# A change to a kernel

A Trainium2 kernel in raw Bass. Each change is traced through the code before it is run; then its result is given, and at the end why.

## The inputs

From the reference program:

~~~python
D_MODEL = 1024
BATCH = 1
SEQ = 1024
DEPTH = 2
DEC_BATCH = 1
DEC_SEQ = 32
PAST_LEN = 512
CHUNK = 64
QBLOCK = 128
HEAD_DIM = 64
ROPE_THETA = 10000.0
EPS = 1e-6
NEG = -1e30
A_HEADS = 4
A_KV_HEADS = 2
A_GROUP = A_HEADS // A_KV_HEADS
WINDOW = 128
B_HEADS = 4
B_SUB = HEAD_DIM // 2
C_HEADS = 4
C_NOPE = 64
C_ROPE = 32
C_QK = C_NOPE + C_ROPE
C_V = 64
C_Q_RANK = 256
C_KV_RANK = 128
M_HEADS = 4
N_MEM = 256
D_FF = 2816
CONV_W = 3
MIX_WIDTH = A_HEADS * HEAD_DIM + B_HEADS * HEAD_DIM + C_HEADS * C_V + M_HEADS * HEAD_DIM
IN_SIZES = (A_HEADS * HEAD_DIM, A_KV_HEADS * HEAD_DIM, A_KV_HEADS * HEAD_DIM,
            2 * B_HEADS * B_SUB, 2 * B_HEADS * B_SUB, B_HEADS * HEAD_DIM,
            C_Q_RANK, C_KV_RANK, C_ROPE, M_HEADS * HEAD_DIM)
IN_COLS = sum(IN_SIZES)
kernel_name = "hybrid_stream_encoder_step"
~~~

The reference program's inputs, by name, type and shape:

~~~text
x_prompt: float32 [1, 1024, 1024]
x_sample: float32 [1, 32, 1024]
cache_a_k: float32 [2, 1, 128, 2, 64]
cache_a_v: float32 [2, 1, 128, 2, 64]
cache_b_k: float32 [2, 1, 512, 8, 32]
cache_b_v: float32 [2, 1, 512, 4, 64]
cache_c_kv: float32 [2, 1, 512, 128]
cache_c_pe: float32 [2, 1, 512, 32]
cache_mem_k: float32 [2, 1, 256, 4, 64]
cache_mem_v: float32 [2, 1, 256, 4, 64]
state_conv: float32 [2, 1, 2, 5632]
mem_prompt: float32 [1, 256, 1024]
norm1_g: float32 [2, 1024]
w_in: float32 [2, 1024, 1952]
a_qn_g: float32 [2, 64]
a_kn_g: float32 [2, 64]
a_sinks: float32 [2, 4]
b_qn_g: float32 [2, 32]
b_kn_g: float32 [2, 32]
b_lambda: float32 [2, 4, 32]
b_subln_g: float32 [2, 64]
c_cq_g: float32 [2, 256]
c_ckv_g: float32 [2, 128]
c_wuq: float32 [2, 256, 384]
c_wukv: float32 [2, 128, 512]
c_qn_g: float32 [2, 96]
c_kn_g: float32 [2, 96]
m_norm_g: float32 [2, 1024]
m_wkv: float32 [2, 1024, 512]
m_qn_g: float32 [2, 64]
m_kn_g: float32 [2, 64]
w_o: float32 [2, 1024, 1024]
norm2_g: float32 [2, 1024]
f_win: float32 [2, 1024, 5632]
f_conv_w: float32 [2, 3, 5632]
f_conv_b: float32 [2, 5632]
f_wout: float32 [2, 2816, 1024]
~~~

## The kernel

This version passes the check below. Parts that the changes do not touch are left out, as marked.

~~~python
import concourse.bass as bass
from concourse import mybir
F32 = mybir.dt.float32
F32R = mybir.dt.float32r
ALU = mybir.AluOpType
ACT = mybir.ActivationFunctionType
AX = mybir.AxisListType
P = 128
DEPTH, D, SEQ, DEC, PAST = 2, 1024, 1024, 32, 512
KC = D // P
T = SEQ + DEC
PT_TILES = SEQ // P
TILES = PT_TILES + 1
# ... lines 14 to 24 left out
def build_program(nc, I, O, consts):
# ... lines 26 to 29 left out
    R_X = R_H + 2 * KC * T * 4
    R_Q = R_X + KC * T * 4
    R_V = R_Q + KC * T * 4
    R_W = R_V + 13 * 256 * 4
# ... lines 34 to 38 left out
        def take(self, name, shape, dtype=F32):
            n = 4
            for s in shape[1:]:
                n *= s
            names[0] += 1
            t = nc_alloc(f"{name}_{names[0]}", list(shape), dtype, offset=self.at)
            self.at += (n + 31) // 32 * 32
            assert self.at <= self.end, (name, self.at - self.end)
            return t
# ... lines 48 to 50 left out
        def take(self, name, shape, dtype=F32):
            n = 4
            for s in shape[1:]:
                n *= s
            for r in self.regions:
                if r.at + (n + 31) // 32 * 32 <= r.end:
                    return r.take(name, shape, dtype)
            raise AssertionError(name)
# ... lines 59 to 62 left out
    rope = rc.take("rope", [P, TILES, ROPE_COLS])
# ... lines 64 to 70 left out
    cpe_all = rc.take("cpe_all", [P, TILES, 32])
    conv_st = rc.take("conv_st", [P, 2, 2, 2 * FC])
    e_tok = rc.take("e_tok", [P, TILES])
    r_tok = rc.take("r_tok", [P, TILES])
# ... lines 75 to 77 left out
    x_t = Region(R_X, R_Q).take("x_t", [P, KC, T])
# ... lines 79 to 82 left out
    ak_hi = Region(R_X, R_Q).take("ak_hi", [P, 1, SEQ + P + DEC], F32R)
    ak_lo = Region(R_X + 4 * (SEQ + P + DEC), R_Q).take("ak_lo", [P, 1, SEQ + P + DEC], F32R)
# ... lines 85 to 88 left out
    sumsq = Region(R_V, R_W).take("sumsq", [P, T])
# ... lines 90 to 96 left out
    kb_s = Region(R_W + 24576, R_END).take("kb_s", [P, 8, PAST + DEC], F32R)
    kc_s = Region(R_W2, R_END).take("kc_s", [P, 8, PAST + DEC], F32R)
    ps = nc.alloc_psum_tensor("ps", [P, 8, 512], F32)
# ... lines 100 to 103 left out
    def sem(name):
        all_sems.append(nc.alloc_semaphore(name))
        return all_sems[-1]
    class S:
# ... lines 108 to 112 left out
        data_loaded0 = sem("data_loaded0")
        data_loaded1 = sem("data_loaded1")
        out0 = sem("out0")
        out1 = sem("out1")
        out2 = sem("out2")
        out3 = sem("out3")
# ... lines 119 to 122 left out
        sq_done = sem("sq_done")
# ... lines 124 to 127 left out
        loads_done = sem("loads_done")
        gain_scaled = sem("gain_scaled")
        fin_done = sem("fin_done")
        tr_low = sem("tr_low")
# ... lines 132 to 134 left out
        tr_done = sem("tr_done")
        tr_copied = sem("tr_copied")
# ... lines 137 to 181 left out
        act_hi = sem("act_hi")
        act_lo = sem("act_lo")
        down_done = sem("down_done")
        x_added = sem("x_added")
        st_saved = sem("st_saved")
        st_in = sem("st_in")
        x_ready = sem("x_ready")
        x_sq = sem("x_sq")
        h_ready = sem("h_ready")
    sem_range = range(all_sems[0].num, all_sems[-1].num + 1)
    assert len(sem_range) == len(all_sems)
    def end_of_block():
        nc.all_engine_barrier(sems_to_clear=sem_range)
    def chain(eng, sem):
        count = [0]
        def link(ins):
            count[0] += 1
            ins.then_inc(sem, 1)
            eng.wait_ge(sem, count[0])
        return link
    def tile_rows(t):
        return P if t < PT_TILES else DEC
    def setup():
# ... lines 205 to 211 stand in the diff
                pool.memset(ident[:, :], 0.0).then_inc(S.pool_step, 1)
                pool.wait_ge(S.pool_step, 1)
                pool.affine_select(out=ident[:, :], in_=ident[:, :], compare_op=ALU.not_equal, fill=1.0, base=0,
# ... lines 215 to 233 stand in the diff
                                            ident[0:r, 0:r])
                    last.then_inc(S.tr_done, 1)
# ... lines 236 to 249 stand in the diff
                dve.memset(eps_c[:, :], EPS)
                dve.memset(head_mean_w[:, :], 0.0).then_inc(S.dve_step, 1)
# ... lines 252 to 258 stand in the diff
            dve.wait_ge(S.sq_done, k + 1)
            if k == 0:
                dve.tensor_copy(sumsq[:, :], sq[:, 0, :]).then_inc(S.x_sq, 1)
            else:
                dve.wait_ge(S.x_sq, k)
                dve.tensor_tensor(sumsq[:, :], sumsq[:, :], sq[:, k % 2, :], ALU.add).then_inc(S.x_sq, 1)
    class FirstNorm:
        NROW = (112, 88, 89)
        MEAN_STEP = 32
        def __init__(self, layer):
# ... lines 269 to 278 left out
            self.mem = w.take("mem", [P, 2, D])
            self.mem_sq = w.take("mem_sq", [P, D])
# ... lines 281 to 284 left out
            self.roots = w.take("roots", [P, TILES])
            self.mem_t = Region(R_V + 4 * T, R_W).take("mem_t", [P, KC, NMEM])
        def sync(self, sp, weights, gains):
# ... lines 288 to 299 left out
            sp.dma_start(x_spill, x_t[:, :, :].rearrange("p k t -> p (k t)")).then_inc(S.x_spilled, 16)
        def sync_rest(self, sp):
# ... lines 302 to 305 left out
            for dst, src in [
# ... lines 307 to 313 left out
            ]:
                sp.dma_start(dst, src).then_inc(S.rest_loaded, 16)
# ... lines 316 to 324 left out
        def tensor(self, pe):
            for t in range(TILES):
                r = tile_rows(t)
                last = pe.matmul(ps[0:r, 3, self.MEAN_STEP * t:self.MEAN_STEP * (t + 1)], sumsq[:, t * P:t * P + r],
# ... lines 329 to 351 left out
        def high(self, act, k):
            act.mul(h_hi[:, k, :], x_t[:, k, :], self.gain_cols[:, k:k + 1]).then_inc(S.norm_hi, 1)
        def low(self, dve, k):
            dve.wait_ge(S.norm_hi, k + 1)
            dve.scalar_tensor_tensor(h_lo[:, k, :], x_t[:, k, :], self.gain_cols[:, k:k + 1],
                                     h_hi[:, k, :].bitcast(F32), ALU.mult, ALU.subtract).then_inc(S.norm_lo, 1)
        def scalar(self, act, split_part):
            act.wait_ge(S.norm_mean, 1)
            for r, t0, t1 in ((P, 0, PT_TILES), (DEC, PT_TILES, TILES)):
                act.activation(self.roots[0:r, t0:t1], self.means(r, t0, t1), ACT.Sqrt, bias=eps_c[0:r, 0:1]).then_inc(S.norm_root, 1)
            act.wait_ge(S.gain_turned, 1)
            act.copy(self.gain_cols[:, :], ps[:, 7, 0:8]).then_inc(S.gain_copied, 1)
# ... lines 364 to 369 left out
            act.copy(cols[:, 0, 0:self.NROW[0]], ps[:, 2, 0:self.NROW[0]]).then_inc(S.cols_copied, 1)
            act.wait_ge(S.cols_copied, 1)
        def scalar_mem(self, act, n):
            if n == 0:
                act.wait_ge(S.mem_loaded, 16)
                for t in range(2):
                    if t:
                        act.wait_ge(S.mem_squared, t)
                    act.activation(self.mem_sq[:, :], self.mem[:, t, :], ACT.Square, accum_out=self.mss[:, t:t + 1]).then_inc(S.mem_squared, 1)
                act.wait_ge(S.mem_squared, 2)
                act.activation(self.mrt[:, :], self.mss[:, :], ACT.Sqrt, scale=1.0 / D, bias=eps_c[:, 0:1]).then_inc(S.mem_root, 1)
# ... lines 381 to 384 left out
        def scalar_rest(self, act):
            for n in (1, 2):
                act.wait_ge(S.cols_turned, n + 1)
                act.copy(cols[:, n, 0:self.NROW[n]], ps[:, (2, 2, 3)[n], 0:self.NROW[n]]).then_inc(S.cols_copied, 1)
# ... lines 389 to 391 left out
        def vector(self, dve, split_part):
            dve.wait_ge(S.norm_root, 2)
            for r, t0, t1 in ((P, 0, PT_TILES), (DEC, PT_TILES, TILES)):
                dve.tensor_scalar(e_tok[0:r, t0:t1], self.means(r, t0, t1), EPS, EPS, ALU.add, ALU.mult).then_inc(S.norm_eps, 1)
            for r, t0, t1 in ((P, 0, PT_TILES), (DEC, PT_TILES, TILES)):
# ... lines 397 to 402 left out
        def vector_mem(self, dve):
            dve.wait_ge(S.mem_root, 1)
            dve.reciprocal(self.mri[:, :], self.mrt[:, :]).then_inc(S.mem_inv, 1)
            dve.tensor_scalar(self.e_mem[:, :], self.mss[:, :], 1.0 / D, EPS, ALU.mult, ALU.add).then_inc(S.mem_eps, 1)
            dve.wait_ge(S.mem_eps, 1)
            dve.tensor_scalar(self.e_mem[:, :], self.e_mem[:, :], EPS, None, ALU.mult).then_inc(S.mem_eps, 1)
        def vector_rest(self, dve, link):
# ... lines 410 to 414 left out
            dve.tensor_reduce(self.lsum[:, :], self.lprod[:, :, :], AX.X, ALU.add).then_inc(S.lam_summed, 1)
# ... lines 416 to 455 left out
    def pieces_stage(layer, pieces, start, loads=(), late_loads=(), norm=None, order=None, over_results=None, results_size=0,
# ... lines 457 to 473 left out
        sq = w.take("sq", [P, e_n])
# ... lines 475 to 558 left out
        def wait_bank(eng, x):
            g = max(q for q in range(NG) if tr_n[q] <= x and tr_n[q + 1] > x)
            if G[g][0].after:
                eng.wait_ge(S.tr_low, a_i[g] + 1)
            else:
                eng.wait_ge(S.tr_copied, x + 1)
# ... lines 565 to 578 left out
        def first_high(act, kk):
            act.wait_ge(w_sem[kk], 16)
            act.copy(w_hi[:, 2 * kk:2 * kk + 2, :], w_raw[:, 2 * kk:2 * kk + 2, :]).then_inc(S.hi_done, 1)
# ... lines 582 to 585 left out
        if True:
            def sync(sp):
# ... lines 588 to 599 left out
                for to, src in loads:
                    sp.dma_start(to, src).then_inc(S.loads_done, 16)
                n_v = 0
                for g, (p, s) in enumerate(G):
                    t0, nt, r = p.steps[s]
                    if p in w_pieces and s == 0:
# ... lines 606 to 608 left out
                        elif late_loads:
                            sp.wait_ge(S.lo_done, 4 * len(w_pieces))
                            for to, src in late_loads:
                                sp.dma_start(to, src).then_inc(S.data_loaded0, 16)
# ... lines 613 to 630 left out
                if n_loads:
                    sp.wait_ge(S.loads_done, n_loads)
            if True:
                def multiply(pe, g):
# ... lines 635 to 641 left out
                    if p.w_col is None and s == 0:
                        pe.wait_ge(S.loads_done, n_loads)
                        if late_loads:
                            n_late = 16 * len(late_loads)
                            if g > first_of[id(w_pieces[-1])]:
                                pe.wait_ge(S.data_loaded0, n_late)
                    if p.placed:
                        q, qs = p.placed(s)
                        pe.wait_ge(S.tr_copied, tr_n[at[id(q), qs] + 1])
# ... lines 651 to 680 left out
            def tensor(pe):
                def turn(g):
                    p, s = G[g]
                    t0, nt, r = p.steps[s]
                    if turned(g):
# ... lines 686 to 689 left out
                        elif s == 0:
                            pe.wait_ge(S.data_loaded0, 16 * len(late_loads))
                    for n, (j, b, m) in enumerate(turned(g)):
# ... lines 693 to 710 left out
                        last.then_inc(S.tr_done, 1)
# ... lines 712 to 731 left out
            def scalar(act):
                def split(p):
                    n = w_pieces.index(p)
                    for kk in range(4):
                        act.wait_ge(w_sem[kk], 16 * (n + 1))
                        act.copy(w_hi[:, 2 * kk:2 * kk + 2, :], stage[:, kk, :, :]).then_inc(S.hi_done, 1)
                if norm:
                    def split_part(kk):
                        act.wait_ge(w_sem[kk], 16)
                        act.copy(w_hi[:, 2 * kk:2 * kk + 2, :], stage[:, kk, :, :]).then_inc(S.hi_done, 1)
# ... lines 742 to 744 left out
                def take(g):
                    p, s = G[g]
                    if not p.computed:
                        return
                    t0, nt, r = p.steps[s]
                    n = n_i[g]
                    act.wait_ge(S.z_done, z_i[g] + 1)
                    if p.normed and n >= 2:
                        act.wait_ge(S.res_done, n - 1)
                    if p.v_out is None and p.cached is None and s == 0 and p.w_col is None:
                        act.wait_ge(S.loads_done, n_loads)
                        if late_loads and g > first_of[id(w_pieces[-1])]:
                            act.wait_ge(S.data_loaded0, 16 * len(late_loads))
                    bank = ps[0:r, z_bank + z_i[g] % 2, 0:nt * p.zw].rearrange("p (t c) -> p t c", c=p.zw)
                    zv = zs[0:r, n % 2, 0:nt * p.zsw].rearrange("p (t c) -> p t c", c=p.zsw) if p.normed else None
                    for to, src, *by_token in p.copies(t0, nt, r, bank, zv):
                        if by_token:
                            for j in range(nt):
                                last = act.mul(to[:, j], src[:, j], by_token[0][0:r, t0 + j:t0 + j + 1])
                        else:
                            last = act.copy(to, src)
                    last.then_inc(S.z_copied, 1)
                    if g in split_after:
                        split(split_after[g])
                    if not p.normed:
                        return
                    act.wait_ge(S.z_copied, z_i[g] + 1)
                    if p.rope_first or p.shared is not None:
                        act.wait_ge(S.pre_rotated, rot_i[g] + 1)
                    if n >= 1:
                        act.wait_ge(S.ss_done, n)
                    act.activation(sq[0:r, 0:nt * p.n_el].rearrange("p (t c) -> p t c", c=p.n_el),
                                   zv[:, :, 0:p.n_el], ACT.Square).then_inc(S.sq_done, 1)
                def root(g):
                    p, s = G[g]
                    if not p.normed:
                        return
                    t0, nt, r = p.steps[s]
                    n = n_i[g]
                    act.wait_ge(S.ss_done, n + 1)
                    if p.eps is eps_c:
                        last = act.activation(rt[0:r, n % 2, 0:nt * p.H], ss[0:r, n % 2, 0:nt * p.H], ACT.Sqrt, scale=1.0 / p.hd,
                                              bias=eps_c[0:r, 0:1])
                    else:
                        for j in range(nt):
                            own = slice(j * p.H, (j + 1) * p.H)
                            last = act.activation(rt[0:r, n % 2, own], ss[0:r, n % 2, own], ACT.Sqrt, scale=1.0 / p.hd,
                                                  bias=p.eps[0:r, t0 + j:t0 + j + 1])
                    last.then_inc(S.rt_done, 1)
                over_free = [False]
                def place(g):
# ... lines 796 to 803 left out
                    for n, (j, b, m) in enumerate(turned(g)):
                        x = tr_n[g] + n
                        act.wait_ge(S.tr_done, x + 1)
                        if p.after:
                            src, hi, _ = after_views(g)
                            if p.late_gain:
# ... lines 810 to 813 left out
                                act.mul(hi, src, p.gain_t[0:p.bw, 0:1]).then_inc(S.tr_copied, 1)
                            else:
                                act.copy(hi, src).then_inc(S.tr_copied, 1)
                            continue
                        dst, b0, c = p.to(t0 + j)
# ... lines 819 to 824 left out
                        act.copy(to, ps[0:p.bw, 4 + x % 4, 0:m * P].rearrange("p (m c) -> p m c", c=P)[:, :, 0:r]
                                 ).then_inc(S.tr_copied, 1)
                def high(g):
# ... lines 828 to 832 left out
                    elif s == 0 and late_loads:
                        act.wait_ge(S.data_loaded0, 16 * len(late_loads))
                    src, hi, lo = split_views(g)
                    act.copy(hi, src).then_inc(S.act_hi, 1)
# ... lines 837 to 860 left out
            def vector(dve):
# ... lines 862 to 907 left out
                def sum_squares(g):
# ... lines 909 to 915 left out
                    dve.wait_ge(S.sq_done, n + 1)
                    if n >= 2:
                        dve.wait_ge(S.rt_done, n - 1)
                    dve.tensor_reduce(ss[0:r, n % 2, 0:nt * p.H], sq[0:r, 0:nt * n_el].rearrange("p (g c) -> p g c", c=p.hd),
                                      AX.X, ALU.add).then_inc(S.ss_done, 1)
                def results(g):
# ... lines 922 to 927 left out
                    if n >= 2:
# ... lines 929 to 931 left out
                        if G[before][0].stack == "plain" or G[before][0].after:
                            dve.wait_ge(S.tr_done, tr_n[before + 1])
# ... lines 934 to 961 left out
                def low(g):
# ... lines 963 to 968 left out
                    elif s == 0 and late_loads:
                        dve.wait_ge(S.data_loaded0, 16 * len(late_loads))
                    src, hi, lo = split_views(g)
                    dve.tensor_tensor(lo, src, hi.bitcast(F32), ALU.subtract).then_inc(S.fin_done, 1)
                def low_turned(g):
                    if not G[g][0].after:
                        return
                    dve.wait_ge(S.tr_copied, tr_n[g] + 1)
                    p = G[g][0]
                    src, hi, lo = after_views(g)
                    if p.late_gain:
                        dve.scalar_tensor_tensor(lo, src, p.gain_t[0:p.bw, 0:1], hi.bitcast(F32), ALU.mult, ALU.subtract
                                                 ).then_inc(S.tr_low, 1)
                    else:
                        dve.tensor_tensor(lo, src, hi.bitcast(F32), ALU.subtract).then_inc(S.tr_low, 1)
# ... lines 984 to 998 left out
            def gpsimd(pool):
                steps = [g for g in range(NG) if G[g][0].rope_first or G[g][0].shared is not None]
                turned_steps = 0
                for i, g in enumerate(steps):
                    p, s = G[g]
                    t0, nt, r = p.steps[s]
                    if p.shared is not None:
                        src, from_load, producer = p.shared(s)
                        pool.wait_ge(S.res_done, n_i[g] - 1)
                        if from_load:
                            pool.wait_ge(S.data_loaded0, 16 * len(late_loads))
# ... lines 1010 to 1031 left out
                    pool.tensor_tensor(z[:, :, p.hd - 32:p.hd], a, b, ALU.add).then_inc(S.pre_rotated, 1)
# ... lines 1033 to 1046 left out
    def attention_stage(jobs, v_of, products, nk, w, prob_at=None, pt_at=None, sinks=False, diff=False, tok=None, tiles=range(TILES),
# ... lines 1048 to 1095 left out
        o_sem = (S.out0, S.out1, S.out2, S.out3)
# ... lines 1097 to 1111 left out
        if True:
# ... lines 1113 to 1196 left out
            def vector(dve):
# ... lines 1198 to 1200 left out
                def maximum(j):
# ... lines 1202 to 1212 left out
                    if sinks:
                        link(dve.tensor_reduce(mx[0:r, 0:nh], v, AX.X, ALU.max, negate=True))
                        link(dve.tensor_tensor(nm[0:r, j % 4, 0:nh], mx[0:r, 0:nh], negsink[0:r, :], ALU.min))
                        dve.tensor_tensor(es[0:r, j % 2, :], sink[0:r, :], nm[0:r, j % 4, 0:nh], ALU.add).then_inc(S.nm_done, 1)
                    else:
                        dve.tensor_reduce(nm[0:r, j % 4, 0:nh], v, AX.X, ALU.max, negate=True).then_inc(S.nm_done, 1)
                def divide(j):
# ... lines 1220 to 1244 left out
                    dve.scalar_tensor_tensor(second, second, rden[0:r, q % 4, 2:3], first, ALU.mult, ALU.add).then_inc(S.p_ready, 1)
# ... lines 1246 to 1362 left out
            def _(sp):
                st.sync(sp)
                if "sync_end" in st.hooks:
                    st.hooks["sync_end"](sp)
            @block.tensor
            def _(pe):
                st.tensor(pe)
            @block.scalar
            def _(act):
                st.scalar(act)
            @block.vector
            def _(dve):
                st.vector(dve)
            @block.gpsimd
            def _(pool):
                st.gpsimd(pool)
# ... lines 1379 to 1382 left out
            def _(sp):
                att.sync(sp)
                nxt.sync(sp)
                att.hooks["sync_end"](sp)
            @block.tensor
            def _(pe):
                att.tensor(pe)
                nxt.tensor(pe)
            @block.scalar
            def _(act):
                att.scalar(act)
                nxt.scalar(act)
            @block.vector
            def _(dve):
                att.vector(dve)
                nxt.vector(dve)
            @block.gpsimd
            def _(pool):
                att.gpsimd(pool)
                nxt.gpsimd(pool)
        end_of_block()
    def joint_of(n_outs, z_bank, sent):
        return dict(outs=n_outs, z_bank=z_bank, sent=sent, o_sem=(S.out0, S.out1, S.out2, S.out3))
# ... lines 1406 to 1539 left out
    def pieces_c(layer):
# ... lines 1541 to 1574 left out
        pieces = [
# ... lines 1576 to 1579 left out
            keys([(t, 1, P) for t in range(4)] + [(4, 1, DEC)],
                 lambda t, r: ckv_s[:, t * P:t * P + r] if t < 4 else ckv_t[:, SEQ:T],
                 lambda s: (cpe_s[:, s, :], True, None) if s < 4 else (cpe_all[0:DEC, PT_TILES, :], False, (ckv, 4)),
                 lambda t: PT_TILES + t,
# ... lines 1584 to 1594 left out
    class OutPreparation:
        def __init__(self, layer):
# ... lines 1597 to 1600 left out
            self.sems = (S.data_loaded0, S.data_loaded1, S.small_loaded, S.loads_done)
# ... lines 1602 to 1609 left out
        def high(self, act, i):
            act.wait_ge(self.sems[i], 16)
            act.copy(h_hi[:, OUT_BY_FEATURE[i], :], self.raw[i]).then_inc(S.pre_high, 1)
# ... lines 1613 to 1627 left out
    def w_o_block(layer, prepared):
        w = Region(R_Q + 16 * T, R_V)
        b_sq = w.take("b_sq", [P, TILES, 256])
        b_ss = w.take("b_ss", [P, TILES, 4])
        b_rt = w.take("b_rt", [P, TILES, 4])
        b_ri = w.take("b_ri", [P, TILES, 4])
        sq = Region(R_V + 4 * T, R_W).take("x_sq", [P, 2, T])
# ... lines 1635 to 1638 left out
        o_tok = w.take("o_tok", [P, TILES, 512])
# ... lines 1640 to 1644 left out
        f_sem = (S.data_loaded0, S.data_loaded1)
        b_parts = [(slice(0, P), slice(0, 4)), (slice(0, P), slice(4, PT_TILES)), (slice(0, DEC), slice(PT_TILES, TILES))]
        def unit_columns(u):
            k, part = units[u]
            n = 512 if part < 2 else DEC
            return k, slice(512 * part, 512 * part + n), ps[:, 6 + u % 2, 0:n]
        with nc.Block() as block:
            @block.sync
            def _(sp):
                wv = I["w_o"][layer].rearrange("(k p) n -> p k n", p=P)
                def load_w(m):
                    if m >= 4:
                        sp.wait_ge(S.act_lo, m - 1)
                    sp.dma_start(stage[:, m % 2, :, :], wv[:, :, m * P:(m + 1) * P]).then_inc(w_sem[m % 2], 16)
                def load_tokens(c, sem):
                    sp.dma_start(o_tok[:, 0:PT_TILES, c:c + 256],
                                 o_tok_dram[0:SEQ, c:c + 256].rearrange("(t p) c -> p t c", p=P)).then_inc(sem, 16)
                    sp.dma_start(o_tok[0:DEC, PT_TILES, c:c + 256], o_tok_dram[SEQ:T, c:c + 256]).then_inc(sem, 16)
                load_tokens(256, S.small_loaded)
                load_tokens(0, S.out3)
                load_w(2)
                load_w(3)
                sp.dma_start(x_t[:, :, :].rearrange("p k t -> p (k t)"), x_spill).then_inc(S.out0, 16)
                for m in range(4, KC):
                    load_w(m)
                win = I["f_win"][layer].rearrange("(k p) (s m c) -> s m p k c", p=P, s=2, c=P)
                for j in range(2):
                    sp.wait_ge(S.act_lo, KC - 1 + j)
                    sp.dma_start(stage[:, j, :, :], win[j, 0]).then_inc(f_sem[j], 16)
                for j in range(2):
                    sp.wait_ge(f_sem[j], 16)
            @block.scalar
            def _(act):
                def split_w(m):
                    if m < 2:
                        act.copy(w_hi[:, m, :, :], prepared.w_raw[m]).then_inc(S.act_hi, 1)
                        return
                    act.wait_ge(w_sem[m % 2], 16 * (m // 2))
                    if m >= 3:
                        act.wait_ge(S.down_done, m - 2)
                    act.copy(w_hi[:, m % 3, :, :], stage[:, m % 2, :, :]).then_inc(S.act_hi, 1)
                def unit_high(u):
                    k, c, src = unit_columns(u)
                    act.wait_ge(S.tr_done, u + 1)
                    if k < 4:
                        act.mul(h_hi[:, k, c], src, subln_c[:, 0:1]).then_inc(S.tr_copied, 1)
                    else:
                        act.copy(h_hi[:, k, c], src).then_inc(S.tr_copied, 1)
                split_w(0)
                split_w(1)
                act.wait_ge(S.out3, 32)
                for rows, tiles in b_parts:
                    act.activation(b_sq[rows, tiles, :], o_tok[rows, tiles, 0:256], ACT.Square).then_inc(S.sq_done, 1)
                act.wait_ge(S.ss_done, 3)
                act.activation(b_rt[:, :, :], b_ss[:, :, :], ACT.Sqrt, scale=1.0 / HD, bias=eps_c[:, 0:1]).then_inc(S.rt_done, 1)
                for u in range(6):
                    unit_high(u)
                split_w(2)
                for u in range(6, 12):
                    unit_high(u)
# ... lines 1705 to 1710 stand in the diff
                    act.activation(sq[:, m % 2, :], x_t[:, m, :], ACT.Square).then_inc(S.x_ready, 1)
                    if m == KC - 2:
                        for j in range(2):
                            act.wait_ge(f_sem[j], 16)
                            act.copy(w_hi[:, 2 - 2 * j, :, :], stage[:, j, :, :]).then_inc(S.act_hi, 1)
            @block.vector
            def _(dve):
                def split_w(m):
                    dve.wait_ge(S.act_hi, m + 1)
                    dve.tensor_tensor(w_lo[:, m % 3, :, :], prepared.w_raw[m] if m < 2 else stage[:, m % 2, :, :], w_hi[:, m % 3, :, :].bitcast(F32),
                                      ALU.subtract).then_inc(S.act_lo, 1)
                def unit_low(u):
                    k, c, src = unit_columns(u)
                    dve.wait_ge(S.tr_copied, u + 1)
                    if k < 4:
                        dve.scalar_tensor_tensor(h_lo[:, k, c], src, subln_c[:, 0:1], h_hi[:, k, c].bitcast(F32),
                                                 ALU.mult, ALU.subtract).then_inc(S.tr_low, 1)
                    else:
                        dve.tensor_tensor(h_lo[:, k, c], src, h_hi[:, k, c].bitcast(F32), ALU.subtract).then_inc(S.tr_low, 1)
                dve.memset(b_ss[:, PT_TILES, :], 1.0).then_inc(S.dve_step, 1)
                dve.wait_ge(S.dve_step, 1)
                split_w(0)
                split_w(1)
                for n, (rows, tiles) in enumerate(b_parts):
                    dve.wait_ge(S.sq_done, n + 1)
                    dve.tensor_reduce(b_ss[rows, tiles, :], b_sq[rows, tiles, :].rearrange("p t (h c) -> p t h c", c=HD),
                                      AX.X, ALU.add).then_inc(S.ss_done, 1)
# ... lines 1738 to 1748 left out
                split_w(2)
                for u in range(6, 12):
                    unit_low(u)
                dve.wait_ge(S.out0, 16)
                def add_sq(m):
                    dve.wait_ge(S.x_ready, m + 1)
                    if m:
                        dve.wait_ge(S.x_sq, m)
                        dve.tensor_tensor(sumsq[:, :], sumsq[:, :], sq[:, m % 2, :], ALU.add).then_inc(S.x_sq, 1)
# ... lines 1758 to 1769 stand in the diff
                        for j in range(2):
# ... lines 1771 to 1777 stand in the diff
                    return dense(pe, w_hi[:, m % 3, k, :], w_lo[:, m % 3, k, :], k, n == 0, n == KC - 1,
                                 h_hi[:, k, :], h_lo[:, k, :], 3 * (m % 2))
                def turn_unit(u):
                    k, part = units[u]
                    if k < 4:
# ... lines 1783 to 1785 left out
                    if u >= 2:
                        pe.wait_ge(S.tr_low, u - 1)
                    c = (k - 2) * P
                    for t in (range(4 * part, 4 * part + 4) if part < 2 else [PT_TILES]):
                        r = tile_rows(t)
                        last = pe.transpose(ps[:, 6 + u % 2, (t % 4) * P:(t % 4) * P + r], o_tok[0:r, t, c:c + P], ident[0:r, 0:r])
                    last.then_inc(S.tr_done, 1)
                for n, k in enumerate(order):
                    if k not in by_feature:
                        pe.wait_ge(S.tr_low, 3 * (n - 3))
# ... lines 1796 to 1817 left out
    UPC = 2 + SEQ + 2 + DEC
    def ffn_block(layer, shared):
# ... lines 1820 to 1827 left out
        sq = up_flat[:, 0:2 * T].rearrange("p (b c) -> p b c", c=T)
        st_t = w.take("st_t", [2 * FC * 2, 2, P])
        w = Region(R_V + 4 * T, R_W)
        prod = w.take("prod", [P, T])
# ... lines 1832 to 1864 left out
        with nc.Block() as block:
            @block.sync
            def _(sp):
                def load(i, j):
                    n, _, sg = number(i, j)
                    if isinstance(n, int) and n < 2:
                        return
                    if not (isinstance(n, int) and n < 4):
                        sp.wait_ge(S.lo_done, n - 3)
                    if j < 4:
                        src = win[j % 2, 2 * i + j // 2]
                        dst = stage[:, sg, :].rearrange("p (k c) -> p k c", c=P)
                    else:
                        src = wout[2 * (i - 1) + j - 4]
                        dst = stage[:, sg, :]
                    sp.dma_start(dst, src).then_inc(w_sem[sg], 16)
                for i in range(3):
                    for j in units(i):
                        load(i, j)
                with sp.Fori(1, (FG - 1) // 2) as pair:
                    for i2 in (2 * pair + 1, 2 * pair + 2):
                        for j in range(6):
                            load(i2, j)
                for j in units(FG):
                    load(FG, j)
                sp.wait_ge(S.tr_copied, 1)
                for half, out in ((0, O["p_conv"]), (1, O["s_conv"])):
                    sp.dma_start(out[layer, 0].rearrange("j (c p) -> (j c) p", p=P), st_t[:, half, :]).then_inc(S.out0, 16)
                sp.wait_ge(S.out0, 32)
            @block.gpsimd
            def _(pool):
                pool.memset(up[:, :, 0:2], 0.0).then_inc(S.pool_step, 1)
                def save(i):
                    for q in range(4):
                        c = (q % 2) * FC + 2 * i + q // 2
                        pool.wait_ge(S.up_copied, 4 * i + q + 1)
                        src = up[:, q % 2, SEQ:SEQ + 68].rearrange("p (a b) -> p a b", b=34)[:, :, 0:2]
                        pool.tensor_copy(conv_st[:, :, :, bass.ds(c, 1)], src.unsqueeze(3)).then_inc(S.st_saved, 1)
                save(0)
                with pool.Fori(1, FG) as i:
                    save(i)
            @block.tensor
            def _(pe):
# ... lines 1908 to 1941 left out
                def body(i, par):
                    for j in range(2 if kind(i) == "first" else 0, 4):
                        up_unit(i, j)
                    if kind(i) != "first":
                        down(i, 1 - par)
# ... lines 1947 to 1957 stand in the diff
                        last = dense(pe, w_hi[:, number(0, j)[1], k * P:(k + 1) * P], w_lo[:, number(0, j)[1], k * P:(k + 1) * P],
                                     k, k == 0, k == KC - 1, h_hi[:, k, :], h_lo[:, k, :], 3 * j)
                        if k == KC - 1:
                            last.then_inc(S.up_done, 1)
                body(0, 0)
# ... lines 1963 to 1972 left out
                last.then_inc(S.tr_done, 1)
            @block.scalar
            def _(act):
                act.wait_ge(S.pool_step, 1)
                def split(i, j):
# ... lines 1978 to 2000 left out
                    act.copy(w_hi[:, ws, :], stage[:, sg, :]).then_inc(S.hi_done, 1)
                def chunk(i, j):
# ... lines 2003 to 2007 left out
                    act.copy(up[:, b, SEQ + 2:SEQ + 4], cols[:, 2, 0:4 * FC].rearrange("p (r c) -> p r c", c=2 * FC)[:, :, bass.ds(c, 1)].rearrange("p r c -> p (r c)")
# ... lines 2009 to 2018 left out
                def high(i, par, j):
# ... lines 2020 to 2023 left out
                    act.copy(act_hi[:, par, q, :], prod[:, :]).then_inc(S.act_hi, 1)
# ... lines 2025 to 2034 left out
                def high_x(k):
                    act.mul(h_hi[:, k, :], x_t[:, k, :], cols[:, 0, gain0 + k:gain0 + k + 1]).then_inc(S.norm_hi, 1)
                def root(b):
                    act.wait_ge(S.norm_mean, b + 1)
                    act.activation(rinv[:, b * BAND:(b + 1) * BAND], ps[:, mean_banks[b], 0:BAND], ACT.Sqrt,
# ... lines 2040 to 2048 stand in the diff
                body(1, 1)
                body(2, 0)
                with act.Fori(1, (FG - 3) // 2) as pair:
                    body(2 * pair + 1, 1)
                    body(2 * pair + 2, 0)
                body(FG - 2, 1)
                body(FG - 1, 0)
                for m in range(KC):
                    act.wait_ge(S.x_added, 8 * (FG - 1) + m + 1)
                    if m >= 2:
                        act.wait_ge(S.x_sq, m - 1)
                    if m == 0:
                        act.wait_ge(S.st_saved, 4 * FG)
                    act.activation(sq[:, m % 2, :], x_t[:, m, :], ACT.Square).then_inc(S.sq_done, 1)
                act.wait_ge(S.tr_done, 1)
                act.copy(st_t[:, :, :], ps[0:4 * FC, 6:8, 0:P]).then_inc(S.tr_copied, 1)
            @block.vector
            def _(dve):
# ... lines 2067 to 2082 left out
                def conv(i, j):
# ... lines 2084 to 2086 left out
                    dve.scalar_tensor_tensor(cv[:, b, :], up[:, b, 1:UPC - 1], cols[:, 0, bass.ds(c + 2 * FC, 1)], cv[:, b, :],
                                             ALU.mult, ALU.add).then_inc(S.dve_step, 1)
                    dve.wait_ge(S.dve_step, 4 * i + j + 1)
                    dve.scalar_tensor_tensor(cv[:, b, :], up[:, b, 0:UPC - 2], cols[:, 0, bass.ds(c, 1)], cv[:, b, :],
                                             ALU.mult, ALU.add).then_inc(S.conv_done, 1)
                def multiply(i, j):
# ... lines 2093 to 2097 left out
                    dve.tensor_tensor(prod[:, 0:SEQ], cv[:, 0, 0:SEQ], cv[:, 1, 0:SEQ], ALU.mult)
                    dve.tensor_tensor(prod[:, SEQ:T], cv[:, 0, SEQ + 2:UPC - 2], cv[:, 1, SEQ + 2:UPC - 2], ALU.mult).then_inc(S.prod_done, 1)
                def low(i, par, j):
                    q = j // 2
                    dve.wait_ge(S.act_hi, 2 * i + q + 1)
                    dve.tensor_tensor(act_lo[:, par, q, :], prod[:, :], act_hi[:, par, q, :].bitcast(F32), ALU.subtract).then_inc(S.act_lo, 1)
                def add(i, m):
                    dve.wait_ge(S.down_done, 8 * (i - 1) + m + 1)
                    xm = x_t[:, m, :].rearrange("p (b c) -> p b c", c=BAND)
                    s0 = 3 * (m % 2)
                    dve.tensor_tensor(xm, ps[:, s0:s0 + 3, 0:BAND], xm, ALU.add).then_inc(S.x_added, 1)
                def body(i, par):
                    for j in range(4):
                        ahead(i, j, split)
                        take_up(i, j)
                        if j == 3 and kind(i) != "first":
                            add(i, 0)
                        conv(i, j)
                        if j == 3 and kind(i) != "first":
                            add(i, 1)
                        if j % 2:
                            multiply(i, j)
                            if j == 3 and kind(i) != "first":
                                add(i, 2)
                            low(i, par, j)
                    if kind(i) != "first":
                        add(i, 3)
                        ahead(i, 4, split)
                        for m in range(4, KC):
                            add(i, m)
                        ahead(i, 5, split)
                def low_x(k):
                    dve.wait_ge(S.norm_hi, k + 1)
                    dve.scalar_tensor_tensor(h_lo[:, k, :], x_t[:, k, :], cols[:, 0, gain0 + k:gain0 + k + 1],
# ... lines 2132 to 2137 stand in the diff
                body(0, 0)
                body(1, 1)
                body(2, 0)
                with dve.Fori(1, (FG - 3) // 2) as pair:
                    body(2 * pair + 1, 1)
                    body(2 * pair + 2, 0)
                body(FG - 2, 1)
                body(FG - 1, 0)
                for m in range(KC):
                    add(FG, m)
                    if m:
                        add_squares(dve, sq, m - 1)
                add_squares(dve, sq, KC - 1)
# ... lines 2151 to 2157 stand in the diff
                for t in range(TILES):
                    r = tile_rows(t)
# ... lines 2160 to 2166 stand in the diff
            @block.scalar
# ... lines 2168 to 2188 stand in the diff
        b = pieces_b(layer)
        joint_stages(attention_m(b), b)
        a = pieces_a(layer)
        joint_stages(attention_b(a), a)
        c = pieces_c(layer)
        joint_stages(attention_a(c), c)
# ... lines 2195 to 2198 left out
_INS = ["x_prompt", "x_sample", "cache_a_k", "cache_a_v", "cache_b_k", "cache_b_v", "cache_c_kv", "cache_c_pe",
# ... lines 2200 to 2240 left out
~~~

## The check

Each version is built for the chip and then run in the instruction-level simulator with its race detector on. The run must end, and the outputs must be finite and agree with the reference within bounds. A version can fail by a data race, a semaphore race, a deadlock, NaN or inf, wrong values, a read of memory that it has not written, or a refusal by the build. The simulator fills memory that was never written with NaN and refuses most reads of bytes that still belong to an earlier tile.

## Change 1, to the kernel above

~~~diff
--- before.py
+++ after.py
@@ -205,7 +205,9 @@
         w = Region(R_H, R_X)
         x_in = w.take("x_in", [P, TILES, D])
         sq = Region(R_W2, R_END).take("sq0", [P, 2, T])
-        groups = [(k, g) for k in range(KC) for g in range(3)]
+        groups = [(k, g) for g in (0, 2, 1) for k in range(KC)]
+        x_sem = (S.data_loaded0, S.data_loaded1, S.loads_done)
+        copied = (S.tr_copied, S.tr_low, S.tr_copied)
         with nc.Block() as block:
             @block.gpsimd
             def _(pool):
@@ -215,19 +217,25 @@
                                    pattern=[[-1, P]], channel_multiplier=1).then_inc(S.pool_step, 1)
             @block.sync
             def _(sp):
-                sp.dma_start(x_in[:, 0:PT_TILES, :], I["x_prompt"][0].rearrange("(t p) d -> p t d", p=P)).then_inc(S.data_loaded0, 16)
-                sp.dma_start(x_in[0:DEC, PT_TILES, :], I["x_sample"][0]).then_inc(S.data_loaded1, 16)
+                xv = I["x_prompt"][0].rearrange("(t p) d -> p t d", p=P)
+                sp.dma_start(x_in[:, 0:4, :], xv[:, 0:4, :]).then_inc(x_sem[0], 16)
+                sp.dma_start(x_in[0:DEC, PT_TILES, :], I["x_sample"][0]).then_inc(x_sem[2], 16)
+                sp.dma_start(x_in[:, 4:8, :], xv[:, 4:8, :]).then_inc(x_sem[1], 16)
                 sp.dma_start(rope[:, 0:PT_TILES, :], consts["rope"].rearrange("(t p) c -> p t c", p=P)).then_inc(S.small_loaded, 16)
                 sp.dma_start(rope[0:DEC, PT_TILES, :], consts["rope"][PAST:PAST + DEC, :]).then_inc(S.small_loaded, 16)
                 sp.wait_ge(S.small_loaded, 32)
             @block.tensor
             def _(pe):
                 pe.wait_ge(S.pool_step, 2)
-                pe.wait_ge(S.data_loaded0, 16)
-                pe.wait_ge(S.data_loaded1, 16)
                 for n, (k, g) in enumerate(groups):
+                    if k == 0:
+                        pe.wait_ge(x_sem[g], 16)
                     if n >= 4:
-                        pe.wait_ge(S.tr_copied, n - 3)
+                        q = n - 4
+                        if q < 2 * KC:
+                            pe.wait_ge(S.tr_copied, q + 1)
+                        else:
+                            pe.wait_ge(S.tr_low, q - 2 * KC + 1)
                     for t in (range(4 * g, 4 * g + 4) if g < 2 else [PT_TILES]):
                         r = tile_rows(t)
                         last = pe.transpose(ps[:, n % 4, (t % 4) * P:(t % 4) * P + r], x_in[0:r, t, k * P:(k + 1) * P],
@@ -236,14 +244,17 @@
             @block.scalar
             def _(act):
                 for n, (k, g) in enumerate(groups):
-                    act.wait_ge(S.tr_done, n + 1)
-                    c = 512 if g < 2 else DEC
-                    act.copy(x_t[:, k, 512 * g:512 * g + c], ps[:, n % 4, 0:c]).then_inc(S.tr_copied, 1)
-                    if g == 2:
-                        act.wait_ge(S.tr_copied, n + 1)
-                        if k >= 2:
-                            act.wait_ge(S.x_sq, k - 1)
-                        act.activation(sq[:, k % 2, :], x_t[:, k, :], ACT.Square).then_inc(S.sq_done, 1)
+                    if g != 1:
+                        act.wait_ge(S.tr_done, n + 1)
+                        c = 512 if g < 2 else DEC
+                        act.copy(x_t[:, k, 512 * g:512 * g + c], ps[:, n % 4, 0:c]).then_inc(S.tr_copied, 1)
+                for k in range(KC):
+                    act.wait_ge(S.tr_low, k + 1)
+                    if k == 0:
+                        act.wait_ge(S.tr_copied, 2 * KC)
+                    if k >= 2:
+                        act.wait_ge(S.x_sq, k - 1)
+                    act.activation(sq[:, k % 2, :], x_t[:, k, :], ACT.Square).then_inc(S.sq_done, 1)
             @block.vector
             def _(dve):
                 dve.memset(mean_w[:, :], 1.0 / D)
@@ -252,7 +263,14 @@
                 dve.wait_ge(S.dve_step, 1)
                 dve.memset(head_mean_w[0:64, 0:64], 1.0 / HD)
                 dve.memset(head_mean_w[64:128, 64:128], 1.0 / HD)
-                add_squares(dve, sq)
+                for k in range(KC):
+                    n = 2 * KC + k
+                    dve.wait_ge(S.tr_done, n + 1)
+                    dve.tensor_copy(x_t[:, k, 512:1024], ps[:, n % 4, :]).then_inc(S.tr_low, 1)
+                    if k >= 2:
+                        add_squares(dve, sq, k - 2)
+                add_squares(dve, sq, KC - 2)
+                add_squares(dve, sq, KC - 1)
         end_of_block()
     def add_squares(dve, sq, k=None):
         for k in range(KC) if k is None else [k]:
@@ -1705,6 +1723,8 @@
                 for m in range(KC):
                     if m + 3 < KC:
                         split_w(m + 3)
+                    if m == KC - 1:
+                        break
                     act.wait_ge(S.x_added, m + 1)
                     if m >= 2:
                         act.wait_ge(S.x_sq, m - 1)
@@ -1758,12 +1778,14 @@
                     else:
                         dve.tensor_copy(sumsq[:, :], sq[:, 0, :]).then_inc(S.x_sq, 1)
                 for m in range(KC):
-                    if m + 3 < KC:
+                    if 2 <= m and m + 3 < KC:
                         split_w(m + 3)
                     dve.wait_ge(S.down_done, m + 1)
                     xm = x_t[:, m, :].rearrange("p (b c) -> p b c", c=BAND)
                     s0 = 3 * (m % 2)
                     dve.tensor_tensor(xm, ps[:, s0:s0 + 3, 0:BAND], xm, ALU.add).then_inc(S.x_added, 1)
+                    if m < 2:
+                        split_w(m + 3)
                     if m:
                         add_sq(m - 1)
                     if m == KC - 2:
@@ -1771,7 +1793,6 @@
                             dve.wait_ge(S.act_hi, KC + j + 1)
                             dve.tensor_tensor(w_lo[:, 2 - 2 * j, :, :], stage[:, j, :, :], w_hi[:, 2 - 2 * j, :, :].bitcast(F32),
                                               ALU.subtract).then_inc(S.act_lo, 1)
-                add_sq(KC - 1)
             @block.tensor
             def _(pe):
                 def chunk(m, n, k):
@@ -1947,11 +1968,13 @@
                 def mean(b):
                     pe.matmul(ps[:, mean_banks[b], 0:BAND], mean_w[:, :], sumsq[:, b * BAND:(b + 1) * BAND],
                               start=True, stop=True).then_inc(S.norm_mean, 1)
-                mean(0)
-                mean(1)
                 for k in range(KC):
                     pe.wait_ge(S.norm_lo, k + 1)
                     if k == 2:
+                        pe.wait_ge(S.x_sq, 1)
+                        mean(0)
+                        mean(1)
+                    if k == 4:
                         pe.wait_ge(S.norm_root, 1)
                         mean(2)
                     for j in range(2):
@@ -2040,9 +2063,10 @@
                                    bias=eps_c[:, 0:1]).then_inc(S.norm_root, 1)
                 high_x(0)
                 high_x(1)
-                root(0)
-                root(1)
+                act.activation(prod[:, :], x_t[:, KC - 1, :], ACT.Square).then_inc(S.x_ready, 1)
                 for k in range(2, KC):
+                    if k in (5, 6):
+                        root(k - 5)
                     high_x(k)
                 root(2)
                 body(0, 0)
@@ -2132,6 +2156,9 @@
                                              h_hi[:, k, :].bitcast(F32), ALU.mult, ALU.subtract).then_inc(S.norm_lo, 1)
                 for k in range(KC):
                     low_x(k)
+                    if k == 1:
+                        dve.wait_ge(S.x_ready, 1)
+                        dve.tensor_tensor(sumsq[:, :], sumsq[:, :], prod[:, :], ALU.add).then_inc(S.x_sq, 1)
                 dve.wait_ge(S.norm_root, BANDS)
                 dve.reciprocal(rinv[:, :], rinv[:, :]).then_inc(S.norm_inv, 1)
                 dve.wait_ge(S.norm_inv, 1)
@@ -2151,7 +2178,8 @@
         end_of_block()
     def finish():
         w = Region(R_Q, R_END)
-        yo = w.take("yo", [P, 2, D])
+        yo = w.take("yo", [P, 4, D])
+        y_sem = (S.out0, S.out1, S.out2, S.out3)
         with nc.Block() as block:
             @block.tensor
             def _(pe):
@@ -2160,7 +2188,7 @@
                     for g in range(2):
                         n = 2 * t + g
                         if n >= 4:
-                            pe.wait_ge(S.tr_copied, n - 3)
+                            pe.wait_ge((S.tr_copied, S.tr_low)[g], t - 1)
                         for i in range(4):
                             last = pe.transpose(ps[0:r, n % 4, i * P:(i + 1) * P], x_t[:, 4 * g + i, t * P:t * P + r], ident[:, :])
                         last.then_inc(S.tr_done, 1)
@@ -2168,21 +2196,28 @@
             def _(act):
                 for t in range(TILES):
                     r = tile_rows(t)
-                    for g in range(2):
-                        n = 2 * t + g
-                        act.wait_ge(S.tr_done, n + 1)
-                        if t >= 2 and g == 0:
-                            act.wait_ge((S.out0, S.out1)[t % 2], 16 * (t // 2))
-                        act.copy(yo[0:r, t % 2, g * 512:(g + 1) * 512], ps[0:r, n % 4, :]).then_inc(S.tr_copied, 1)
+                    act.wait_ge(S.tr_done, 2 * t + 1)
+                    if t >= 4:
+                        act.wait_ge(y_sem[t % 4], 16 * (t // 4))
+                    act.copy(yo[0:r, t % 4, 0:512], ps[0:r, (2 * t) % 4, :]).then_inc(S.tr_copied, 1)
+            @block.vector
+            def _(dve):
+                for t in range(TILES):
+                    r = tile_rows(t)
+                    dve.wait_ge(S.tr_done, 2 * t + 2)
+                    if t >= 4:
+                        dve.wait_ge(y_sem[t % 4], 16 * (t // 4))
+                    dve.tensor_copy(yo[0:r, t % 4, 512:1024], ps[0:r, (2 * t + 1) % 4, :]).then_inc(S.tr_low, 1)
             @block.sync
             def _(sp):
                 for t in range(TILES):
                     r = tile_rows(t)
-                    sp.wait_ge(S.tr_copied, 2 * t + 2)
+                    sp.wait_ge(S.tr_copied, t + 1)
+                    sp.wait_ge(S.tr_low, t + 1)
                     dst = O["y_prompt"][0, t * P:(t + 1) * P, :] if t < PT_TILES else O["y_sample"][0]
-                    sp.dma_start(dst, yo[0:r, t % 2, :]).then_inc((S.out0, S.out1)[t % 2], 16)
-                sp.wait_ge(S.out0, 16 * 5)
-                sp.wait_ge(S.out1, 16 * 4)
+                    sp.dma_start(dst, yo[0:r, t % 4, :]).then_inc(y_sem[t % 4], 16)
+                for q in range(4):
+                    sp.wait_ge(y_sem[q], 16 * len(range(q, TILES, 4)))
     setup()
     with nc.Fori(0, DEPTH) as layer:
         group_m(layer)
~~~

### Trace

1. Hunks in order.
- setup: `groups` is reordered to g = 0, 2, 1. The x load is split over `x_sem`. PE waits per group, DVE copies g=1 on `tr_low`, and ACT squares after its copies.
- w_o_block ACT: the square of chunk KC-1 is dropped.
- w_o_block DVE: `split_w(3)` and `split_w(4)` move behind the add, and `add_sq(KC - 1)` is removed.
- ffn PE: `mean(0)` and `mean(1)` move to k=2 behind `x_sq`. `mean(2)` moves to k=4 behind `norm_root`.
- ffn ACT: a Square into `prod` increments `x_ready`. `root(0)` and `root(1)` move to k=5, 6.
- ffn DVE: `sumsq += prod` after `low_x(1)` increments `x_sq`.
- finish: `yo` gets 4 slots and `y_sem`. ACT copies g=0, DVE copies g=1.

2. setup loads. n = 0..7 is g=0, 8..15 is g=2, 16..23 is g=1. At n=0 PE waits `data_loaded0` (tiles 0..3), at n=8 `loads_done` (`x_sample`), at n=16 `data_loaded1` (tiles 4..7). Each semaphore carries one DMA and each wait is for 16, so the three loads match their readers.

3. setup bank reuse. n=4: q=0, `tr_copied >= 1`, ACT's copy out of bank 0. n=19: q=15, `tr_copied >= 16`. n=20: q=16, `tr_low >= 1`, DVE's copy of group 16 out of bank 0. n=23: `tr_low >= 4`, group 19, bank 3. Can ACT and DVE sit in one bank? DVE reads bank 0 for n=16 after `tr_done >= 17`, and that transpose waited `tr_copied >= 13`, ACT's last read of bank 0. The banks are handed over cleanly.

4. setup squares. The Square of k waits `tr_low >= k+1` and, at k=0, `tr_copied >= 16`, so all three column ranges of `x_t[:, k, :]` are written. Is there a cycle? DVE issues copies 0, 1, 2, then add(0), which needs `sq_done >= 1`; Square 0 needs `tr_low >= 1` and `tr_copied >= 16`. Square 2 needs `x_sq >= 1` from add(0). Copy 4 needs PE n=20, which needs `tr_low >= 1`. Add(5) follows copy 7, then add(6), add(7); Square 7 needs `x_sq >= 6` from add(5). Every wait points backwards.

5. w_o_block. DVE order becomes add 0, split 3, add 1, split 4, add_sq(0), split 5, add 2. `act_lo` still counts splits in order. `split_w(3)` needs `act_hi >= 4`; ACT's split 3 needs `down_done >= 1` and load 3. ACT's split 4 needs load 4, which waits `act_lo >= 3` (split 2, issued earlier). Load 5 waits `act_lo >= 4`, given right after add 0. The PE waits of this block are left out. ACT's `break` comes at m=7, after the m=6 copies; the waits that go are `x_added >= 8` and `x_sq >= 6`, which guarded only the dropped Square. `add_sq(0..6)` need `x_ready` 1..7, and seven Squares remain. `sumsq` leaves the block holding chunks 0..6.

6. ffn, ACT's Square into `prod`. `prod` lies at `R_V + 4 * T`, past `sumsq`, with shape [P, T] like `x_t[:, 7, :]`. The first PE write to `x_t` goes through `add(1, m)`, far later. DVE waits `x_ready >= 1`, adds into `sumsq`, and PE waits `x_sq >= 1` before the means. `multiply` later writes `prod` on DVE after `norm_root >= BANDS`, which descends from `x_sq` through `norm_mean`. The data path holds.

7. ffn, cycle check. PE at k=4 waits `norm_lo >= 5`, then `norm_root >= 1`. ACT runs `high_x(2..4)`, then `root(0)` at k=5, which needs `norm_mean >= 1` from PE at k=2, which needs `norm_lo >= 3` and `x_sq >= 1`. `root(1)` needs `norm_mean >= 2`; `high_x(5)` follows `root(0)`. `root(2)` needs `mean(2)` at k=4. Nothing waits on itself. `mean_banks` is left out; `mean(2)` keeps its wait for `root(0)`.

8. ffn, PSUM bits. The means now start in the middle of open accumulation groups in banks `3 * j` onward, that is 0..5. The Trainium skill, "PSUM — Partial Sum Buffer", states that a first matmul clears the written-bits only of the bank holding its output. The old `mean(2)` already ran at k=2 while banks 0..5 were open, and three bands with a wait for `root(0)` leave banks 6 and 7, but the values of `mean_banks` are not printed, so this rests on inference.

9. ffn, the count of `x_sq`. Does the new increment disturb the tail of the same block? Semaphores clear only at `end_of_block()`, so `x_sq` is now 1, not 0, when the tail starts. The tail runs `add_squares(dve, sq, k)`: k=0 does `tensor_copy(sumsq, sq[:, 0, :]).then_inc(S.x_sq, 1)`, raising it to 2. k=1 waits `dve.wait_ge(S.x_sq, 1)`, met long before by the early add, then reads and writes `sumsq`. Between copy and add, DVE issues `add(FG, 2)` and waits `sq_done >= 2`; Square 1 waits only `x_added`, so it carries no news of the copy. The Trainium skill, "VectorE: DVE Perf Modes", warns that a same-engine read after write is not safe without a semaphore; it measured that one intervening op removed the staleness, but no semaphore now links the pair.

10. The same offset across engines. ACT's tail has `if m >= 2: act.wait_ge(S.x_sq, m - 1)` before writing `sq[:, m % 2, :]`. At m=2 it waits `x_sq >= 1`, now met by the early add, plus `x_added` for `add(FG, 2)`. DVE order is add 0, add 1, add_squares(0), add 2, so the read of `sq[:, 0, :]` is only issued before add 2, and the wait meant to prove its completion is void. At m=7, `x_sq >= 6` is met by add_squares(4) while slot 1 was last read by add_squares(5). Every tail wait is one short. Each value is still reached by one fixed increment in DVE order, so the waits are unambiguous; what is lost is the explicit order on `sq` and `sumsq`. The final count 9 blocks nobody.

11. finish. t=2, g=0 (n=4, bank 0) waits `tr_copied >= 1`; g=1 (bank 1) waits `tr_low >= 1`; t=8 waits 7, tile 6's copies from banks 0 and 1. ACT uses banks 0, 2 and DVE banks 1, 3. Slot reuse: t=4 waits `out0 >= 16`, t=8 `out0 >= 32`. Final waits are 48, 32, 32, 32. `yo` takes 16384 bytes from `R_Q`, inside its first 33792. DVE reading PSUM into SBUF is legal.

12. Weighing. setup, w_o_block and finish close. The ffn prologue closes apart from unprinted banks. The one fault is the extra `x_sq` increment, present on every schedule: the tail's `sumsq` copy and the following add have no semaphore between them, and ACT's overwrite of `sq[:, 0, :]` no longer waits for DVE's read. If completion of a later DVE instruction is taken to cover earlier ones, `x_added` and `sq_done` give only part of that order, since the k=1 add still lacks it. The forecast is a data race on `sumsq` or `sq` in the tail of the first layer's ffn_block.

Verdict before the run: it fails with a data race (chance of passing: 27 in 100).

### Result

The version failed with a data race.

~~~text
RaceCondition: Single-core race (core 0)
READ(sumsq_29_77) without proper synchronization with prior op WRITE(sumsq_29_77) which is DVE instruction #1420, but this READ is only synchronized with DVE instructions through #1419.
Prior Instruction I-14874 : DVE TensorCopy wait:S[sq_done]>=1 out=[dt.float32@sumsq_29_77_set:[[1056, 128], [1, 1056]]] in=[dt.float32@up_175_10795_set:[[2184, 128], [1, 1056]]]  update:S[x_sq]++1
Current Instruction I-14879 : DVE TensorTensor wait:S[x_sq]>=1 out=[dt.float32@sumsq_29_77_set:[[1056, 128], [1, 1056]]] in=[dt.float32@sumsq_29_77_set:[[1056, 128], [1, 1056]], dt.float32@up_175_10795_set+1056:[[2184, 128], [1, 1056]]] op=AluOpType.add  update:S[x_sq]++1
~~~

## Trying a fix

Step 9 found it: I-14874 is the tail's copy into `sumsq`, I-14879 the next add, whose `x_sq` wait for 1 the early add met. The early add needs its own semaphore, which also mends step 10's waits; `mem_inv` likely is unused here, and `add_squares` stays shared.

~~~diff
--- before.py
+++ after.py
@@ -1972,5 +1972,5 @@
                     pe.wait_ge(S.norm_lo, k + 1)
                     if k == 2:
-                        pe.wait_ge(S.x_sq, 1)
+                        pe.wait_ge(S.mem_inv, 1)
                         mean(0)
                         mean(1)
@@ -2159,5 +2159,5 @@
                     if k == 1:
                         dve.wait_ge(S.x_ready, 1)
-                        dve.tensor_tensor(sumsq[:, :], sumsq[:, :], prod[:, :], ALU.add).then_inc(S.x_sq, 1)
+                        dve.tensor_tensor(sumsq[:, :], sumsq[:, :], prod[:, :], ALU.add).then_inc(S.mem_inv, 1)
                 dve.wait_ge(S.norm_root, BANDS)
                 dve.reciprocal(rinv[:, :], rinv[:, :]).then_inc(S.norm_inv, 1)
~~~

With the early add counted on `mem_inv`, `x_sq` enters the tail at 0, so every wait there again counts the copy or add it names, on DVE and on ACT. PE still waits for the early add before the means. The risks are a use of `mem_inv` in left-out lines of `ffn_block`, and a fault in `finish` or in the unprinted `mean_banks` that this race hid. Both look small. Chance of passing: 88 in 100.

The patched version passed the check.

The run confirms that moving the early increment and PE's wait to `mem_inv` removes the race; it was not run on a chip. The patch cures the fault: `x_sq` counts only the tail's updates there, and no overlap or part of the change is given up. That `mem_inv` is free in `ffn_block` was a guess at left-out lines; the pass bears it out for the check. No run tested `finish` or `mean_banks` alone.

## Why change 1 failed

The deciding rule behind the message: a DVE read of a DVE write needs a wait that reaches the writer or an explicit drain between them. In the kernel before the change the tail's copy gave the first increment of `x_sq` in the block, so the next add's wait for 1 covered it.

Harm on a chip is not settled (not run). The Trainium skill, "VectorE: DVE Perf Modes", measured stale same-engine reads on trn2 but found one intervening DVE op removed them, and `add(FG, 2)` stands between the pair. For this pair that measurement and the message point different ways, though the page adds that AWS's compiler also treats such a read as needing a semaphore.

The trace in hindsight. Step 9 decided it. Step 6 is false in "The first PE write to `x_t` goes through `add(1, m)`": that write is DVE's `tensor_tensor`. The result reports only the `sumsq` pair. The message counts synchronization through a DVE instruction number, so a wait on a later DVE instruction covers earlier ones. By that count step 12 is false in "ACT's overwrite of `sq[:, 0, :]` no longer waits for DVE's read", and step 10 overstates the loss on `sq`: Square m waits `x_added` for `add(FG, m)`, which DVE issues after `add_squares(dve, sq, m - 2)`. Step 10's ACT waits stay in the patched version and are no longer short. Step 8 guessed `mean_banks`, and step 5 lacked PE's waits other than the printed `tr_low` ones. The patched version keeps those lines and the simulator accepts them, which settles nothing about the chip.

To carry over. When a change adds an increment to a semaphore already used in the same block, find every later wait on it up to the next clear and recount each threshold. Same-engine read-after-write waits in shared helpers such as `add_squares` count too.
